# A change to a kernel

A Trainium2 kernel in raw Bass. Each change is traced through the code before it is run; then its result is given, and at the end why.

## The inputs

From the reference program:

~~~python
D_MODEL = 2048
BATCH = 1
SEQ = 256
DEPTH = 1
N_MIXERS = 4
MEM_LEN = 256
RMS_EPS = 1e-6
NEG = -1e30
BIG = 1e30
SSD_EXPAND = 2
SSD_D_INNER = SSD_EXPAND * D_MODEL
SSD_HEAD_DIM = 64
SSD_N_HEADS = SSD_D_INNER // SSD_HEAD_DIM
SSD_N_GROUPS = 8
SSD_HPG = SSD_N_HEADS // SSD_N_GROUPS
SSD_D_STATE = 128
SSD_CONV = 4
SSD_CHUNK = 128
SSD_CONV_DIM = SSD_D_INNER + 2 * SSD_N_GROUPS * SSD_D_STATE
SSD_IN_DIM = SSD_D_INNER + SSD_CONV_DIM + SSD_N_HEADS
NSA_HEAD_DIM = 128
NSA_N_HEADS = D_MODEL // NSA_HEAD_DIM
NSA_KV_GROUPS = 4
NSA_HPG = NSA_N_HEADS // NSA_KV_GROUPS
NSA_KV_DIM = NSA_KV_GROUPS * NSA_HEAD_DIM
NSA_CMP_BLOCK = 32
NSA_CMP_STRIDE = 16
NSA_CMP_HIDDEN = 256
NSA_SLC_BLOCK = 64
NSA_TOPK = 16
NSA_N_LOCAL = 2
NSA_WINDOW = 512
NSA_Q_BLOCK = 64
NSA_WIN_Q_BLOCK = 128
NSA_IN_DIM = NSA_N_HEADS * NSA_HEAD_DIM + 6 * NSA_KV_DIM + 3 * NSA_N_HEADS
SGU_CHUNK = 128
SGU_WIDTH = 2 * D_MODEL
SGU_GROUPS = 8
SGU_GROUP_DIM = SGU_WIDTH // SGU_GROUPS
XA_HEADS = 4
def setup_inputs(seed=0):
    out = dict(first_inputs(seed))
    for name, value in second_inputs(seed + 1).items():
        if name != "x":
            out[name + "_2"] = value
    return out
def setup_inputs(seed=0):
    import zlib
    import numpy as np
    out = dict(_drawn_inputs(seed))
    spreads = {}
    factors = {'ffn_conv_b': 3.42,
     'kv_norm_g_2': 8.0,
     'fgate_b_2': 64.0,
     'norm1_g_2': 5.354,
     'norm2_g_2': 8.0,
     'conv_b_2': 8.0,
     'final_g_2': 7.958}
    for name, (base, spread) in spreads.items():
        noise = np.random.default_rng([zlib.crc32(name.encode()), seed]).standard_normal(out[name].shape)
        drawn = base * np.exp(spread * noise) if base else spread * noise
        out[name] = __import__('jax').numpy.asarray(drawn.astype(out[name].dtype))
    for name, factor in factors.items():
        out[name] = (out[name] * factor).astype(out[name].dtype)
    return out
~~~

## The kernel

This version passes the check below. Parts that the changes do not touch are left out, as marked.

~~~python
from contextlib import ExitStack
import numpy as np
import concourse.bass as bass
from concourse import mybir
F32 = mybir.dt.float32
F32R = mybir.dt.float32r
ALU = mybir.AluOpType
ACT = mybir.ActivationFunctionType
AX_X = mybir.AxisListType.X
P = 128
L = 256
TT = L // P
# ... lines 13 to 15 left out
NB = D // BLK
# ... lines 17 to 23 left out
CONV_CH = (DI + 2 * GROUPS * NST) // P
SSD_TAPS = 4
# ... lines 26 to 28 left out
FC = F // P
FB = F // BLK
FFN_TAPS = 3
# ... lines 32 to 118 left out
    use, n = {}, [0] * 4
    for name, i, b in order:
        use[name, i] = (b, n[b])
# ... lines 122 to 150 left out
def program(nc, I, out):
    with ExitStack() as ctx:
# ... lines 153 to 157 left out
        hT_hi, hT_lo = hT[:, :, 0, :], hT[:, :, 1, :]
# ... lines 159 to 257 left out
        PB = [ctx.enter_context(nc.psum_tensor(f"PB{k}", [P, BLK], F32)) for k in range(4)]
# ... lines 259 to 284 left out
        h_hi_done = sem("h_hi_done")
# ... lines 286 to 326 left out
        def col(name, k):
            return cols[:, bass.ds(k + COLS[name][0], 1)]
# ... lines 329 to 332 left out
        def keys(tt, causal=True):
# ... lines 334 to 358 left out
        def split_count(n, tt, b):
            if n in BY_GROUP:
                return 8 * t_idx(n) + 2 * b + tt + 1
            at = FIRST_TILE_ORDER.index(b) if tt == 0 and n in BY_TILE else b
            return 8 * t_idx(n) + 4 * tt + at + 1
# ... lines 364 to 487 left out
        def _(pool):
# ... lines 489 to 506 left out
            def branch_root(post, scale=None):
# ... lines 508 to 511 left out
                if scale is not None:
                    sc = scale[:, 1:2]
# ... lines 514 to 518 left out
                if scale is not None:
# ... lines 520 to 594 left out
                    n = keys(tt)
                    if i < AH:
                        base, own_part = score[:, tt, 0:n], skew[:, i, (1 + tt) * P - n:(1 + tt) * P][:, ::-1]
                    else:
                        base, own_part = mask[:, tt, 0:n], cum_rows[:, i - AH, 0:n]
                    ins = nc.gpsimd.tensor_tensor(head_bias[i % 2][:, ragged[tt]], base, own_part, ALU.add)
                ins.then_inc(bias_ready, 1)
            pool.wait_ge(skew_landed, 16)
            pool.wait_ge(score_ready, 1)
            in2_full(pool, "values", 3)
            for i in range(AH):
                biases(i)
            pool.wait_ge(bias_ready, AH)
            pool.wait_ge(cum_stored, 16)
            pool.dma_start(cum_rows, bass.AP(cum_d.tensor, 0, [[0, P], [L, BH], [1, L]])).then_inc(cum_landed, 16)
            pool.wait_ge(cum_landed, 16)
            for i in range(AH, MIX):
                biases(i)
            in2_full(pool, "pv", MIX - 1)
            pool.dma_start(xn_big, x_d.rearrange("p (a n) -> p a n", a=TT)).then_inc(x_back, 16)
            inverse_root(N_2)
            pool.wait_ge(ffn_mul, 2 * FB)
            load_gain(I["final_g_2"])
            inverse_root(N_FIN, (0,))
            pool.wait_ge(gain_landed, 64)
            for nb in (0, 1):
                pool.wait_ge(x_new, x_count(5, 1, nb))
                gain_bank(nc.gpsimd, nb).then_inc(gained_early, 1)
            inverse_root(N_FIN, (1,))
        @block.scalar
        def _(act):
            def hi(q, land, j, n=4 * BLK, land_sem=None, first=False):
                act.wait_ge(land_sem or raw_landed[j], land)
                if not first:
                    act.wait_ge(quad_used, q - 3 + j)
                dst, src = (w_hi[:, j, :], raw[:, j, :]) if n == 4 * BLK else (quad(w_hi, j, n), quad(raw, j, n))
                nc.scalar.activation(dst, src, ACT.Copy).then_inc(hi_ready, 1)
            def hi_unit(unit, n=4 * BLK, js=range(4), first=False):
                for j in js:
                    hi(4 * unit, landed(unit), j, n, None, first)
            def hi_bc(g, j):
                act.wait_ge(c_landed[j], g * 16 + 16)
                hi(g * 12 + 4 * U_SSD, g * 48 + landed(U_SSD), j, 2 * NST)
            def evac(q, pair, dst, norm, n=BLK, func=ACT.Copy, c0=0):
                act.wait_ge(rstd_done, nth(norm, TT - 1))
                act.wait_ge(quad_used, q + 4)
                for tt in range(TT):
                    ins = nc.scalar.activation(dst[:, tt, 0:n], PB[2 * pair + tt][:, c0:c0 + n], func, scale=rstd(norm)[:, tt:tt + 1])
                ins.then_inc(proj_evac, 1)
            def square(n, tt, src, scratch):
                nc.scalar.activation(scratch, src, ACT.Square, accum_out=ssq(n)[:, tt:tt + 1]).then_inc(sq_done, 1)
            def h_hi(n, tt, gain, k0, quads=None, banks=range(4)):
                for b in banks:
                    if quads is not None:
                        act.wait_ge(quad_used, quads + b)
                    bank, full, _, uses = h_bank(n, tt, b)
# ... lines 651 to 659 stand in the diff
                for j in js:
                    ready(j)
                    nc.scalar.activation(hT_hi[:, j, :], src[:, j, :], ACT.Copy).then_inc(xs_hi, 1)
            def down_rest(name):
                unit, _, n, src = DOWN[name]
                with nc.scalar.Fori(0, n - 1) as i:
                    for j in range(4):
                        hi(i * 4 + 4 * (unit + 1), i * 16 + landed(unit + 1), j)
                        nc.scalar.activation(hT_hi[:, j, :], chunk(src, i * 4 + (4 + j)), ACT.Copy).then_inc(xs_hi, 1)
            def square_bank(n, tt, nb, src, scratch, each=None):
                k = tt * NB + nb
                ins = nc.scalar.activation(scratch[:, tt, nb * BLK:(nb + 1) * BLK], src, ACT.Square, accum_out=ssq_parts[:, k:k + 1])
                if nb == NB - 1:
                    ins.then_inc(sq_done, 1)
                elif each is not None:
                    ins.then_inc(each, 1)
            def square_sums(post, k, unit, tt, banks=range(NB)):
                for nb in banks:
                    acc_landed(act, k, unit, tt, nb)
                    square_bank(post, tt, nb, acc[tt][nb][:, :], xn_big, bank_squared)
            def square_residual(n, k, tt, scratch):
                for nb in range(NB):
                    act.wait_ge(x_new, x_count(k, tt, nb))
                    square_bank(n, tt, nb, xt[:, tt, nb * BLK:(nb + 1) * BLK], scratch)
            def after_down(unit, post, n, k, gain, k0, scratch=xn_big):
                if post is not None:
                    square_sums(post, k, unit, 0)
                hi_unit(unit, js=(0, 1))
                h_hi(n, 0, gain, k0, None, FIRST_TILE_ORDER[0:1])
                hi_unit(unit, js=(2,))
                if post is not None:
                    square_sums(post, k, unit, 1, (0,))
                act.wait_ge(quad_used, 4 * unit - 1)
                h_hi(n, 0, gain, k0, None, FIRST_TILE_ORDER[1:2])
                if post is not None:
                    square_sums(post, k, unit, 1, (1, 2, 3))
                act.wait_ge(quad_used, 4 * unit)
                h_hi(n, 0, gain, k0, None, FIRST_TILE_ORDER[2:3])
                hi_unit(unit, js=(3,))
                h_hi(n, 0, gain, k0, None, FIRST_TILE_ORDER[3:4])
                square_residual(n, k, 0, scratch)
                h_hi(n, 1, gain, k0, None, (0, 1))
                square_residual(n, k, 1, scratch)
                h_hi(n, 1, gain, k0, None, (2, 3))
            def hi_bcd(j):
                act.wait_ge(c_landed[j], 16)
                act.wait_ge(dt_landed[j], 16)
                hi(4 * U_SSD, landed(U_SSD), j, BCD, None, True)
            load_rows(act, True)
            act.wait_ge(pool_own, 2)
            nc.scalar.activation(mx[:, 0:1], ones[:, 0:1], ACT.Copy)
            for j in range(4):
                hi_bcd(j)
                if j == 0:
                    act.wait_ge(cols_ready, 1)
                for tt in range(TT):
# ... lines 716 to 726 left out
            def decays(g):
                act.wait_ge(diff_ready, g + 1)
                nc.scalar.activation(x[:, 0:2048], x[:, 0:2048], ACT.Exp).then_inc(decay_ready, 1)
            def states_out(uses):
                act.wait_ge(tf[0], uses)
                nc.scalar.activation(states, T[0][:, :], ACT.Copy).then_inc(te[0], 1)
            def y_out(g, after):
                for b in range(2):
                    act.wait_ge(tf[2 + b], after * 2 + tb[2 + b])
                    for c in range(2):
                        k = g * 4 + (2 * b + c)
                        ins = nc.scalar.activation(chunk(bigc, k), T2[2 + b][:, c, :], ACT.Copy, scale=col("ssd_norm_g", k))
                    ins.then_inc(te[2 + b], 1)
            def half_low(q, pair, dst):
                act.wait_ge(quad_used, q)
                for f in range(2):
                    ins = nc.scalar.activation(dst[:, f, :], PB[2 * pair + f][:, L:2 * L], ACT.Copy)
                ins.then_inc(ssd_low, 1)
            def group(g, prev, nxt):
                q = g * 12 + 4 * U_SSD
                land = lambda k: g * 48 + landed(U_SSD + k)
                def hi_next(j):
                    if nxt:
# ... lines 750 to 752 left out
                if prev:
                    for j in range(4):
                        hi(q + 4, land(1), j)
                    half_low(q + 4, 0, u_bc)
                    states_out(t0_states(g - 1) + 1)
                else:
                    hi(q + 4, land(1), 0)
                    for tt in range(TT):
                        square(N_X, tt, xt[:, tt, :], xn_big[:, tt, :])
                    hi(q + 4, land(1), 1)
                    time_steps_out()
                    hi(q + 4, land(1), 2)
                    time_steps_exp()
                    hi(q + 4, land(1), 3)
                    hi(q + 8, land(2), 0)
                    half_low(q + 6, 1, u_xs[:, 0:2, :])
                    act.wait_ge(cols_ready, 2)
                    act.wait_ge(exp_asked, 2)
                    nc.scalar.activation(dte, dte, ACT.Exp).then_inc(exp_done, 1)
                    nc.scalar.activation(eacs, acs[:, 1, :], ACT.Exp).then_inc(exp_done, 1)
                if prev:
                    hi(q + 8, land(2), 0)
                    half_low(q + 6, 1, u_xs[:, 0:2, :])
                hi(q + 8, land(2), 1)
                if prev:
                    act.wait_ge(bc_scaled, g)
                    act.wait_ge(tf[1], t1_from(g - 1) + 1)
                else:
                    act.wait_ge(tf[0], tb[0] + 1)
                for k in range(2):
                    c = g + (32 + 8 * k)
                    ins = nc.scalar.activation(bc[:, k, :], u_bc[:, k, :] if prev else T2[0][:, k, :], ACT.Identity, bias=col("ssd_conv_b", c),
                                               scale=col("ssd_conv_w", c + (SSD_TAPS - 1) * CONV_CH))
                ins.then_inc(bc_tap, 1)
                hi(q + 8, land(2), 2)
                if prev:
                    act.wait_ge(bc_tapped, g)
                else:
                    act.wait_ge(te[0], tb[0] + 1)
                nc.scalar.activation(big[:, 10240:10752], big[:, 10240:10752], ACT.Silu).then_inc(bc_ready, 1)
                if prev:
                    y_out(g - 1, g)
                hi(q + 8, land(2), 3)
                half_low(q + 8, 0, u_xs[:, 2:4, :])
                hi_next(0)
                act.wait_ge(xs_scaled, g + 1)
                for k in range(4):
                    c = g * 4 + k
                    ins = nc.scalar.activation(xc[:, k, :], u_xs[:, k, :], ACT.Identity, bias=col("ssd_conv_b", c),
                                               scale=col("ssd_conv_w", c + (SSD_TAPS - 1) * CONV_CH))
                ins.then_inc(xs_tap, 1)
                if nxt:
                    decays(g)
                    hi_next(1)
                else:
# ... lines 808 to 820 stand in the diff
            group(GROUPS - 1, True, False)
            states_out(t0_states(GROUPS - 1) + 1)
            y_out(GROUPS - 1, GROUPS)
            act.wait_ge(te[3], tb[3] + 2 * GROUPS)
            down_rest("wout")
            after_down(U_XQ, N_P1, N_H1, 1, "norm_pre", KC)
            def hi_mem(b):
                for tt in range(TT):
                    h_hi(N_MEM, tt, "norm_mem", 0, 4 * U_XQ + 1, (b,))
            def square_mem():
                for tt in range(TT):
                    for k, half_ in enumerate(mem_cols[tt]):
                        at = TT * tt + k
                        act.wait_ge(mem_landed[tt], 32)
                        ins = nc.scalar.activation(xn_big[:, tt, k * 1024:(k + 1) * 1024], half_, ACT.Square, accum_out=ssq_parts[:, at:at + 1])
                    ins.then_inc(sq_done, 1)
            for j in range(3):
                hi_unit(U_K, js=(j,))
                hi_mem(j)
            hi_unit(U_K, js=(3,))
            evac(4 * U_XQ, 0, u2[:, 0], N_H1, XW)
            hi_mem(3)
            hi_unit(U_V, js=(0,))
            square_mem()
            hi_unit(U_V, js=(1, 2))
            evac(4 * U_K, 1, u2[:, 1], N_MEM, XW)
            hi_unit(U_V, js=(3,))
            def exps(k, p, src, then, causal=True):
                par = k % 2
                for tt in range(TT):
                    n = keys(tt, causal)
                    ins = nc.scalar.activation(p[par][:, tt, 0:n], src(tt)[:, 0:n], ACT.Exp,
                                               bias=mx[:, 2 * par + tt:2 * par + tt + 1],
                                               accum_out=den[:, 2 * par + tt:2 * par + tt + 1])
                ins.then_inc(then, 1)
            def xa_exps(h):
                act.wait_ge(s_max, h + 1)
                if h >= 2:
                    xa_full(act, h - 2, 2)
                exps(h, prob, lambda tt: T2[2 + h % 2][:, tt, :], te[2 + h % 2], False)
            def prob_out(h):
                b = h % 2
                xa_full(act, b, 2 + h // 2)
                nc.scalar.activation(probT[h], T[b][:, :], ACT.Copy).then_inc(te[b], 1)
            hi_unit(U_XO, js=(0,))
            for h in (0, 1):
                xa_exps(h)
            hi_unit(U_XO, js=(1,))
            for h in (0, 1):
                prob_out(h)
            for h in (2, 3):
                xa_exps(h)
            hi_unit(U_XO, js=(2,))
            evac(4 * U_V, 0, xa_v, N_MEM, XW)
            for h in (2, 3):
# ... lines 876 to 881 left out
            def ffn(n, norm, down_name):
# ... lines 883 to 885 left out
                def conv(i, dst, src, c0, tap):
                    for k in range(4):
                        c = i * 4 + k
                        ins = nc.scalar.activation(dst(c, k), src(k), ACT.Identity, bias=col(cb, c + c0),
                                                   scale=col(cw, c + (c0 + (FFN_TAPS - 1) * 2 * FC)))
                    ins.then_inc(tap, 1)
                def low_out(q, banks, dst):
                    act.wait_ge(quad_used, q + 4)
                    for f in range(4):
                        ins = nc.scalar.activation(dst[:, f, :], banks[f][:, L:2 * L], ACT.Copy)
# ... lines 896 to 913 left out
                def pair(i, first=False, last=False):
# ... lines 915 to 920 left out
                    if first:
                        evac(q, 0, u2[:, 0], norm)
# ... lines 923 to 955 left out
            def unit_low(k, a):
# ... lines 957 to 961 left out
                for f in range(2):
                    ins = nc.scalar.activation(staged(k)[:, 2 * a + f, :], PB[2 * a + f][:, L:2 * L], ACT.Copy)
# ... lines 964 to 970 left out
            def in2_copy(name, i, dst, src, func=ACT.Copy, scale=1.0):
                in2_full(act, name, i)
                nc.scalar.activation(dst, src, func, scale=scale).then_inc(te[in2_bank(name, i)], 1)
# ... lines 974 to 1001 left out
                        hi(4 * U_ODD, 48, j, ODD, odd_landed[j])
                    else:
                        hi_unit(U_IN2 + k + 1, js=(j,))
                    if k in HALVES:
                        if j % 2:
                            unit_low(k, j // 2)
                    elif j == 3:
                        unit_evac(k)
                        if U_IN2 + k == U_ODD:
                            odd_in()
                    attention(4 * k + j)
                    if 4 * k + j == S_FIRST:
                        down_first("wo2", lambda h: in2_taken(act, "pv", h))
            for h in range(MIX - LATE, MIX):
                in2_taken(act, "pv", h)
            down_rest("wo2")
            after_down(U_UP2, None, N_2, 4, "norm2_g_2", 0, tmp_big)
            ffn(2, N_2, "dn2")
            for tt in range(TT):
                square_residual(N_FIN, 5, tt, xn_big)
            act.wait_ge(gained_early, 2)
            act.wait_ge(rstd_done, nth(N_FIN, 1))
            s = slice(0, 2 * BLK)
            nc.scalar.activation(tmp_big[:, 1, s], tmp_big[:, 1, s], ACT.Copy, scale=rstd(N_FIN)[:, 1:2]).then_inc(scaled_out, 1)
            act.wait_ge(scaled_out, 1)
            act.dma_start(out[0, P:2 * P, s], tmp_big[:, 1, s]).then_inc(out_stored, 16)
        @block.tensor
        def _(pe):
            def bank_free(b, uses):
                if not isinstance(uses, int) or uses:
                    pe.wait_ge(te[b], uses)
            def up(q, pair, n, evac_before, after=None, norm=None, inside={}, entry=False):
                def products(j, tt, first=0, last=3, between={}):
                    wh, wl = quad(w_hi, j, n), quad(w_lo, j, n)
                    for c in range(4):
                        k = 4 * j + c
                        for t in tt:
                            o = PB[2 * pair + t][:, 0:n]
                            h, l = (a[:, k, t * P:(t + 1) * P] for a in (hT_hi, hT_lo))
                            nc.tensor.matmul(o, h, wh[:, c, :], start=(j == first and c == 0), stop=False)
                            nc.tensor.matmul(o, h, wl[:, c, :], start=False, stop=False)
                            ins = nc.tensor.matmul(o, l, wh[:, c, :], start=False, stop=(j == last and c == 3))
                            if (c, t) in between:
                                between[c, t]()
                        if c in between:
                            between[c]()
                    return ins
                by_tile = norm is not None and norm[0] in BY_TILE
                def split(tt, j):
                    _, _, empty, uses = h_bank(norm[0], tt, j)
                    pe.wait_ge(empty, uses + 1)
                by_quad = norm is not None and norm[0] in BY_GROUP
                if evac_before is not None:
                    pe.wait_ge(proj_evac, evac_before)
                if by_tile:
                    for j in FIRST_TILE_ORDER:
# ... lines 1058 to 1064 stand in the diff
                        split(0, j)
                    if entry and j == 0:
                        pe.wait_ge(lo_ready, q + 1)
                        products(0, (0,), between={1: inside[0]})
                        split(1, 0)
                        products(0, (1,)).then_inc(quad_used, 1)
                        continue
                    if norm is not None:
                        split(1, j)
                    if not by_tile:
                        pe.wait_ge(lo_ready, q + j + 1)
                    ins = products(j, (1,) if by_tile else (0, 1), between=inside.get(j, {}))
                    ins.then_inc(quad_used, 1)
                    if by_tile and j == 0:
                        norm_transposes(norm[0], norm[1], 1, (2, 3))
                    if after and j in after:
                        after[j]()
            def down(name, plan, then=None):
                unit, xi, n, _ = DOWN[name]
                def tile(j, tt, first, last, banks=range(NB)):
                    h, l = (t[:, j, tt * P:(tt + 1) * P] for t in (hT_hi, hT_lo))
                    for a, w in ((h, w_hi), (h, w_lo), (l, w_hi)):
                        for nb in banks:
                            ins = nc.tensor.matmul(acc[tt][nb][:, :], a, w[:, j, nb * BLK:(nb + 1) * BLK],
                                                   start=(first and j == 0 and a is h and w is w_hi),
                                                   stop=(last and j == 3 and a is l))
                    return ins
                def operands(q, xq, j):
                    pe.wait_ge(xs_lo, xq + j + 1)
                    pe.wait_ge(lo_ready, q + j + 1)
                def first_unit_in_parts(q, xq):
                    for part, (tt, banks, free, hooks) in enumerate(plan):
                        free()
                        for j in range(4):
                            if part == 0:
                                operands(q, xq, j)
                            ins = tile(j, tt, True, False, banks)
                            if part == len(plan) - 1:
                                ins.then_inc(quad_used, 1)
                            if j in hooks:
                                hooks[j]()
                def first_unit(q, xq, last):
                    for tt in range(TT):
                        for part, (banks, free, hooks) in enumerate(plan[tt]):
                            free()
                            for j in range(LAST_QUADS[tt] if last else 4):
                                if tt == 0 and part == 0:
                                    operands(q, xq, j)
                                ins = tile(j, tt, True, last, banks)
                                if tt == 1 and part == len(plan[tt]) - 1:
                                    ins.then_inc(quad_used, 1)
                                if j in hooks:
                                    hooks[j]()
                                if last and tt == 1:
                                    turn_first(j)
# ... lines 1120 to 1131 left out
                def turn_first(at):
                    if then is not None and at in FIRST_TILE_AT:
                        norm_transposes(then, xt, 0, (FIRST_TILE_AT[at],))
# ... lines 1135 to 1164 left out
            def norm_transposes(n, src, tt, banks=range(4)):
                for b in banks:
                    bank, full, empty, uses = h_bank(n, tt, b)
                    if uses:
                        pe.wait_ge(empty, uses)
                    pe.wait_ge(x_new, x_count(BY_TILE.index(n) + 1, tt, max(b, FIRST_TILE_BANK[b]) if tt == 0 else b))
                    for c in range(4):
                        k = 4 * b + c
                        ins = nc.tensor.transpose(bank[:, c * P:(c + 1) * P], src[:, tt, k * P:(k + 1) * P], ident[:, :])
                    ins.then_inc(full, 1)
            def turn_group(n, b):
                for tt in range(TT):
                    bank, full, empty, uses = h_bank(n, tt, b)
# ... lines 1178 to 1183 left out
                    for c in range(4):
                        k = 4 * b + c
                        part = xt[:, tt, k * P:(k + 1) * P] if n == N_X else mem_cols[tt][b // 2][:, k % 8 * P:(k % 8 + 1) * P]
                        ins = nc.tensor.transpose(bank[:, c * P:(c + 1) * P], part, ident[:, :])
# ... lines 1188 to 1237 left out
            def half_unit(q, js, views, pair, after):
                k = 0
                for j in js:
                    wh, wl = views(j)
                    pe.wait_ge(lo_ready, q + j + 1)
                    for c in range(KC // len(js)):
                        both = hT[:, k, :, :].rearrange("p a t -> p (a t)")
                        for f in range(2):
# ... lines 1246 to 1248 left out
                            ins = nc.tensor.matmul(o[:, 0:L], wl[:, c, s], hT_hi[:, k, :], start=False, stop=(k == KC - 1))
# ... lines 1250 to 1372 left out
            def up_turned(q, banks, free, after={}, uses=None):
                for j in range(4):
                    wh, wl = quad(w_hi, j, BLK), quad(w_lo, j, BLK)
                    pe.wait_ge(lo_ready, q + j + 1)
                    for c in range(4):
                        k = 4 * j + c
                        both = hT[:, k, :, :].rearrange("p a t -> p (a t)")
                        for f in range(4):
# ... lines 1381 to 1386 left out
                            ins = nc.tensor.matmul(banks[f][:, 0:L], wl[:, c, s], hT_hi[:, k, :], start=False, stop=(k == KC - 1))
# ... lines 1388 to 1390 left out
            def ffn(n, norm, down_name, done, then):
# ... lines 1392 to 1414 left out
                up(4 * unit, 0, BLK, None, None, (norm, xt))
# ... lines 1416 to 1427 left out
            def turn_unit(k):
                pe.wait_ge(proj_evac, E_IN2 + k)
                for b in range(2):
                    bank = PB[2 * (k % 2) + b]
                    for c in range(2):
                        for tt in range(TT):
                            ins = nc.tensor.transpose(bank[:, c * L + tt * P:c * L + (tt + 1) * P],
# ... lines 1435 to 1537 left out
                        head_values(2 * (f - S_VALUES[0]) + b)
                if f in S_QK:
                    scores(S_QK.index(f))
                if f - 1 in S_QK:
                    mix_turn(S_QK.index(f - 1))
                if f in S_PV:
                    mix_weighted(S_PV.index(f))
            for k, (kind, half_, _) in enumerate(IN2_UNITS):
                hooks = {j: lambda f=4 * k + j: attention(f) for j in range(4)}
                q = 4 * (U_IN2 + k)
                if k in HALVES:
                    for a in range(2):
                        if k > HALVES[0]:
                            pe.wait_ge(in2_joined[a], k - HALVES[0])
                        elif a == 0:
                            pe.wait_ge(turn_taken, 2)
                        else:
                            pe.wait_ge(proj_evac, E_ODD)
                        half_unit(q, (2 * a, 2 * a + 1), lambda j: (wide(w_hi, j), wide(w_lo, j)), a, hooks)
                    continue
                if kind == "bv":
                    pe.wait_ge(in2_joined[half_], len(HALVES))
                up(q, half_ if kind == "bv" else k, ODD if kind == "odd" else BLK, None, hooks, (N_1, xt) if k == 0 else None)
            def late(n):
                return lambda: mix_weighted(MIX - LATE + n)
            down("wo2", [(0, (0, 1), lambda: pe.wait_ge(proj_evac, E_BV), {2: late(0), 3: late(1)}),
                         (0, (2, 3), lambda: pe.wait_ge(proj_evac, E_BV + 1), {0: late(2), 1: late(3)}),
                         (1, range(NB), lambda: banks_free(N_2), {})], N_2)
            ffn(2, N_2, "dn2", "end", None)
        @block.vector
        def _(dve):
            own = Chain(dve, dve_own)
            V = nc.vector
            marks = iter(range(1, idle.shape[1]))
            def signal(semaphore):
                k = next(marks)
                V.memset(idle[:, k:k + 1], 0.0).then_inc(semaphore, 1)
            def lo(q, j, n=4 * BLK):
                dve.wait_ge(hi_ready, q + j + 1)
                dst, src, h = (w_lo[:, j, :], raw[:, j, :], w_hi[:, j, :]) if n == 4 * BLK else \
                    (quad(w_lo, j, n), quad(raw, j, n), quad(w_hi, j, n))
                V.tensor_tensor(dst, src, h.bitcast(F32), ALU.subtract).then_inc(lo_ready, 1)
            def lo_unit(unit, n=4 * BLK, js=range(4)):
                for j in js:
                    lo(4 * unit, j, n)
            def mean(n, tt, width):
                s = ssq(n)[:, tt:tt + 1]
                V.tensor_scalar(s, s, 1.0 / width, EPS, ALU.mult, ALU.add).then_inc(ms_done, 1)
            def means(n, width):
                for tt in range(TT):
                    dve.wait_ge(sq_done, sq_count(n, tt))
                    mean(n, tt, width)
            def bank_sums(n, tt):
                dve.wait_ge(sq_done, sq_count(n, tt))
                own(V.tensor_reduce(ssq(n)[:, tt:tt + 1], ssq_parts[:, tt * NB:(tt + 1) * NB], AX_X, ALU.add))
# ... lines 1593 to 1601 stand in the diff
                    ins.then_inc(empty, 1)
            def down_first(name, js=range(4)):
                _, xi, _, src = DOWN[name]
                for j in js:
                    dve.wait_ge(xs_hi, xi + j + 1)
                    V.tensor_tensor(hT_lo[:, j, :], src[:, j, :], hT_hi[:, j, :].bitcast(F32), ALU.subtract).then_inc(xs_lo, 1)
            def down_rest(name):
                unit, xi, n, src = DOWN[name]
                with V.Fori(0, n - 1) as i:
                    for j in range(4):
                        lo(i * 4 + 4 * (unit + 1), j)
                        dve.wait_ge(xs_hi, i * 4 + (xi + 4 + j + 1))
                        V.tensor_tensor(hT_lo[:, j, :], chunk(src, i * 4 + (4 + j)), hT_hi[:, j, :].bitcast(F32), ALU.subtract)\
                            .then_inc(xs_lo, 1)
            def branch_mean(post, tt, scale):
                s1 = ssq(post)[:, tt:tt + 1]
                bank_sums(post, tt)
                if scale is not None:
                    own(V.tensor_tensor(s1, s1, scale[:, tt:tt + 1], ALU.mult))
                    own(V.tensor_tensor(s1, s1, scale[:, tt:tt + 1], ALU.mult))
                mean(post, tt, D)
            def branch_scaled(post, tt, k, banks):
                dve.wait_ge(gain_landed, 16 * k)
                marks = []
                for nb in banks:
                    s = slice(nb * BLK, (nb + 1) * BLK)
                    if nb == NB - 1:
                        dve.wait_ge(sq_done, sq_count(post, tt))
                    else:
                        dve.wait_ge(bank_squared, ((k - 1) * TT + tt) * (NB - 1) + nb + 1)
                    marks.append(own.mark(V.tensor_tensor(tmp_big[:, tt, s], acc[tt][nb][:, :], u[:, s], ALU.mult)))
                return marks
            def branch_added(post, tt, scale, marks, third=None):
                r1 = rstd(post)[:, tt:tt + 1]
                dve.wait_ge(rstd_done, nth(post, tt))
                if scale is not None and tt == 0:
                    own(V.tensor_tensor(r1, r1, scale[:, tt:tt + 1], ALU.mult))
                for nb in range(NB):
                    s = slice(nb * BLK, (nb + 1) * BLK)
                    dve.wait_ge(dve_own, marks[nb])
                    V.scalar_tensor_tensor(xt[:, tt, s], tmp_big[:, tt, s], r1, xt[:, tt, s], ALU.mult, ALU.add).then_inc(x_new, 1)
                    if third is not None and nb == 2:
                        third()
            def product_added(tt, k, unit, src, third=None):
                for nb in range(NB):
                    s = slice(nb * BLK, (nb + 1) * BLK)
                    acc_landed(dve, k, unit, tt, nb)
                    V.tensor_tensor(xt[:, tt, s], acc[tt][nb][:, :], src[:, tt, s], ALU.add).then_inc(x_new, 1)
                    if third is not None and nb == 2:
                        third()
            def after_down(unit, k, post, scale, n, gain, k0):
                def scaled(tt, banks):
                    return [] if post is None else branch_scaled(post, tt, k, banks)
                def added(tt, marks, third=None):
                    if post is None:
                        product_added(tt, k, unit, xn_big, third)
                    else:
                        branch_added(post, tt, scale, marks, third)
                marks = scaled(0, range(NB))
                if post is not None:
                    branch_mean(post, 0, scale)
                added(0, marks)
                lo_unit(unit, js=(0, 1))
                h_lo(n, 0, gain, k0, FIRST_TILE_ORDER[0:1])
# ... lines 1666 to 1675 stand in the diff
                    bank_sums(n, tt)
                    mean(n, tt, D)
            def softplus(tmp, ask):
                terms = 7
                own(V.tensor_scalar(tmp[1], tmp[0], 0.0, None, ALU.max))
                V.scalar_tensor_tensor(tmp[2], tmp[0], -1.0, tmp[0], ALU.mult, ALU.min).then_inc(exp_asked, 1)
                dve.wait_ge(exp_done, ask)
                own(V.tensor_scalar(tmp[3], tmp[2], 2.0, None, ALU.add))
                own(V.reciprocal(tmp[4], tmp[3]))
                own(V.tensor_tensor(tmp[5], tmp[2], tmp[4], ALU.mult))
                own(V.tensor_tensor(tmp[6], tmp[5], tmp[5], ALU.mult))
                own(V.tensor_scalar(tmp[7], tmp[6], 1.0 / (2 * terms + 1), None, ALU.mult))
                for k in range(terms - 1, 0, -1):
                    own(V.scalar_tensor_tensor(tmp[7], tmp[7], 1.0 / (2 * k + 1), tmp[6], ALU.add, ALU.mult))
                own(V.scalar_tensor_tensor(tmp[7], tmp[7], 1.0, tmp[5], ALU.add, ALU.mult))
                own(V.scalar_tensor_tensor(tmp[0], tmp[7], 2.0, tmp[1], ALU.mult, ALU.add))
            def tap(dst, src, shift, w):
                return V.scalar_tensor_tensor(dst[:, shift:L], src[:, 0:L - shift], w, dst[:, shift:L], ALU.mult, ALU.add)
            dve.wait_ge(tf[2], 1)
            V.tensor_copy(cols[:, 0:FIRST_ROWS], T[2][:, 0:FIRST_ROWS]).then_inc(te[2], 1)
            dve.wait_ge(te[2], 1)
            signal(cols_ready)
            for j in range(4):
                lo_unit(U_SSD, BCD, (j,))
                for tt in range(TT):
                    h_lo(N_X, tt, "norm_pre", 0, (j,))
            def other_cols():
                dve.wait_ge(tf[2], TB["params"][2] + 1)
                V.tensor_copy(cols[:, FIRST_ROWS:P], T[2][:, FIRST_ROWS:P]).then_inc(te[2], 1)
                for b in range(2):
                    dve.wait_ge(tf[b], TB["params"][b] + 1)
                    c0 = P + b * BLK
                    n = min(BLK, NCOL - c0)
                    V.tensor_copy(cols[:, c0:c0 + n], T[b][:, 0:n]).then_inc(te[b], 1)
                dve.wait_ge(te[1], TB["params"][1] + 1)
                signal(cols_ready)
            def time_steps():
                dve.wait_ge(proj_evac, E_DT)
                dve.wait_ge(small_landed, 48)
                own(V.memset(yssq[:, 0, :], 0.0))
                dve.wait_ge(rstd_done, nth(N_X, TT - 1))
                for tt in range(TT):
                    V.tensor_scalar(ssd_diag[:, tt, :], ident[:, :], rstd(N_X)[:, tt:tt + 1], None, ALU.mult)
                t0 = sp_tmp[0].rearrange("p (a h) -> p a h", a=TT)
                own(V.tensor_tensor(t0, t0, dt_bias.unsqueeze(1).broadcast_to([P, TT, HEADS]), ALU.add))
                softplus(sp_tmp, 2)
                own(V.tensor_copy(vb[:, 0:128], sp_tmp[0]))
                V.scalar_tensor_tensor(da, dt, -1.0, a_log.unsqueeze(1).broadcast_to([P, TT, HEADS]), ALU.mult, ALU.mult)\
                    .then_inc(da_ready, 1)
            def sums():
                dve.wait_ge(tf[2], TB["dt"][2] + 1)
                own(V.tensor_copy(vb[:, 256:384], T[2][:, 0:128]))
                own(V.tensor_copy(rstd_row, T[2][:, L:2 * L]))
                own(V.tensor_tensor(dte, T[2][:, 128:192], acs[:, 0, :], ALU.subtract))
                signal(te[2])
                signal(exp_asked)
# ... lines 1732 to 1754 left out
            def bc_taps(g, prev):
                dve.wait_ge(bc_tap, g + 1)
                for t in range(SSD_TAPS - 2, -1, -1):
                    for k in range(2):
                        ins = tap(bc[:, k, :], u_bc[:, k, :] if prev else T2[0][:, k, :], SSD_TAPS - 1 - t,
                                  col("ssd_conv_w", g + (32 + 8 * k + t * CONV_CH)))
# ... lines 1761 to 1763 left out
            def xs_taps(g):
                dve.wait_ge(xs_tap, g + 1)
                for t in range(SSD_TAPS - 2, -1, -1):
                    for k in range(4):
                        ins = tap(xc[:, k, :], u_xs[:, k, :], SSD_TAPS - 1 - t, col("ssd_conv_w", g * 4 + (k + t * CONV_CH)))
# ... lines 1769 to 1813 left out
            def group(g, prev, nxt):
                q = g * 12 + 4 * U_SSD
                def lo_next(j):
                    if nxt:
# ... lines 1818 to 1848 left out
                if not nxt:
# ... lines 1850 to 1852 left out
                if nxt:
# ... lines 1854 to 1880 left out
            def xa_turned(use, dst, scale):
                for b in range(2):
                    xa_full(dve, b, use)
                    V.tensor_scalar(dst[:, 2 * b:2 * b + 2, :], T2[b], scale, None, ALU.mult).then_inc(te[b], 1)
# ... lines 1885 to 1929 left out
            def ffn(n, norm, down_name):
                unit, _, tb, cw, cb = FFN[n]
                m0, u0 = (n - 1) * FB, (n - 1) * (2 * FB - 1)
                def spread_rstd():
                    dve.wait_ge(rstd_done, nth(norm, TT - 1))
                    for tt in range(TT):
                        ins = V.tensor_scalar(rstd_diag[:, tt, :], ident[:, :], rstd(norm)[:, tt:tt + 1], None, ALU.mult)
# ... lines 1937 to 1941 left out
                def scaled(dst):
                    V.tensor_tensor(dst, dst, rstd_row.unsqueeze(1).broadcast_to([P, 4, L]), ALU.mult).then_inc(up_ready, 1)
                def gate_taps(i, first):
                    dve.wait_ge(gate_tap, i + (m0 + 1))
                    src = (lambda k: PB[2 + k // 2][:, (k % 2) * L:(k % 2 + 1) * L]) if first else (lambda k: gate_u[:, k, :])
                    for t in range(FFN_TAPS - 2, -1, -1):
                        for k in range(4):
                            ins = tap(chunk(bigc, i * 4 + k), src(k), FFN_TAPS - 1 - t, col(cw, i * 4 + (k + t * 2 * FC)))
# ... lines 1950 to 1952 left out
                def val_taps(i):
                    dve.wait_ge(val_tap, i + (m0 + 1))
                    for t in range(FFN_TAPS - 2, -1, -1):
                        for k in range(4):
                            ins = tap(vbc[:, k, :], val_u[:, k, :], FFN_TAPS - 1 - t, col(cw, i * 4 + (k + FC + t * 2 * FC)))
# ... lines 1958 to 1966 left out
                def pair(i, first=False, last=False):
# ... lines 1968 to 1972 left out
                    else:
                        joined(i * 2 + u0, PB, gate_u, lambda f: gate_bank_taken)
                        dve.wait_ge(gate_bank_taken, i * 4 + 4 * ((n - 1) * (FB - 1)))
                        scaled(gate_u)
# ... lines 1977 to 1988 left out
                    scaled(val_u)
# ... lines 1990 to 2210 left out
~~~

## The check

Each version is built for the chip and then run in the instruction-level simulator with its race detector on. The run must end, and the outputs must be finite and agree with the reference within bounds. A version can fail by a data race, a semaphore race, a deadlock, NaN or inf, wrong values, a read of memory that it has not written, or a refusal by the build. The simulator fills memory that was never written with NaN and refuses most reads of bytes that still belong to an earlier tile.

## Change 1, to the kernel above

~~~diff
--- before.py
+++ after.py
@@ -651,9 +651,8 @@
                     act.wait_ge(full, uses + 1)
                     for c in range(4):
                         k = 4 * b + c
-                        ins = nc.scalar.activation(hT_hi[:, k, tt * P:(tt + 1) * P], bank[:, c * P:(c + 1) * P], ACT.Copy,
-                                                   scale=col(gain, k0 + k))
-                    ins.then_inc(h_hi_done, 1)
+                        nc.scalar.activation(hT_hi[:, k, tt * P:(tt + 1) * P], bank[:, c * P:(c + 1) * P], ACT.Copy,
+                                             scale=col(gain, k0 + k)).then_inc(h_hi_done, 1)
             def down_first(name, ready, js=range(4)):
                 unit, _, _, src = DOWN[name]
                 act.wait_ge(quad_used, 4 * unit - 3)
@@ -808,13 +807,14 @@
                     down_first("wout", lambda j: act.wait_ge(te[3], tb[3] + 2))
                     hi_next(1)
                     hi_next(2)
-                    decays(g)
                 act.wait_ge(xs_tapped, g + 1)
                 nc.scalar.activation(big[:, 9216:10240], big[:, 9216:10240], ACT.Silu).then_inc(xc_ready, 1)
                 if nxt:
                     hi_next(2)
                 hi_next(3)
                 evac(q + 8, 1, zs, N_X, BLK, ACT.Silu)
+                if not nxt:
+                    decays(g)
             group(0, False, True)
             with nc.scalar.Fori(1, GROUPS - 1) as g:
                 group(g, True, True)
@@ -1058,7 +1058,7 @@
                         split(0, j)
                         pe.wait_ge(lo_ready, q + j + 1)
                         products(j, (0,), FIRST_TILE_ORDER[0], FIRST_TILE_ORDER[3],
-                                 {1 + b: lambda b=b: norm_transposes(norm[0], norm[1], 1, (b,)) for b in range(2)}
+                                 {b: lambda b=b: norm_transposes(norm[0], norm[1], 1, (b,)) for b in range(2)}
                                  if j == FIRST_TILE_ORDER[3] else {})
                 for j in range(4):
                     if by_quad:
@@ -1593,9 +1593,9 @@
             def h_lo(n, tt, gain, k0, banks=range(4)):
                 for b in banks:
                     bank, _, empty, _ = h_bank(n, tt, b)
-                    dve.wait_ge(h_hi_done, split_count(n, tt, b))
                     for c in range(4):
                         k = 4 * b + c
+                        dve.wait_ge(h_hi_done, 4 * split_count(n, tt, b) + (c - 3))
                         s = slice(tt * P, (tt + 1) * P)
                         ins = V.scalar_tensor_tensor(hT_lo[:, k, s], bank[:, c * P:(c + 1) * P], col(gain, k0 + k),
                                                      hT_hi[:, k, s].bitcast(F32), ALU.mult, ALU.subtract)
@@ -1666,10 +1666,11 @@
                 marks = scaled(1, (0,))
                 lo_unit(unit, js=(2,))
                 h_lo(n, 0, gain, k0, FIRST_TILE_ORDER[1:2])
-                marks += scaled(1, (1, 2, 3))
+                marks += scaled(1, (1, 2))
                 h_lo(n, 0, gain, k0, FIRST_TILE_ORDER[2:3])
                 lo_unit(unit, js=(3,))
                 h_lo(n, 0, gain, k0, FIRST_TILE_ORDER[3:4])
+                marks += scaled(1, (3,))
                 added(1, marks, lambda: h_lo(n, 1, gain, k0, (0,)))
                 h_lo(n, 1, gain, k0, (1, 2, 3))
                 for tt in range(TT):
~~~

### Trace

1. The hunks, in order.
- Hunk 1, ScalarE `h_hi`: `h_hi_done` is incremented by each of the four copies from `bank` into `hT_hi`, no longer once per bank.
- Hunk 2, ScalarE `group`: for the last group `decays(g)` moves behind the `Silu`, `hi_next(3)` and `evac(q + 8, 1, zs, ...)`; touches `x[:, 0:2048]`, `diff_ready`, `decay_ready`, `xc_ready`, `proj_evac`.
- Hunk 3, TensorE `up`: the `norm_transposes` of tile 1, banks 0 and 1, move from after chunks c = 1, 2 to after c = 0, 1; touches `full`, `empty`, `x_new`.
- Hunk 4, VectorE `h_lo`: the wait on `h_hi_done` moves into the c loop, with value `4 * split_count(n, tt, b) + (c - 3)`.
- Hunk 5, VectorE `after_down`: `scaled(1, (3,))` moves behind `h_lo` of the last first-tile bank; touches `acc[1][3]`, `tmp_big`, `sq_done`, `marks`.

2. Counts for hunks 1 and 4. Take S = `split_count(n, tt, b)`, the number of banks finished including this one. The banks before it give 4(S−1) increments, and copy c raises the count to 4(S−1)+c+1 = 4S+c−3. That equals the new wait.
- First bank, a `BY_GROUP` norm with `t_idx` 0, b = 0, tt = 0: S = 1, waits 1, 2, 3, 4.
- b = 0, tt = 1: S = 2, waits 5 to 8.
- b = 3, tt = 1: S = 8, waits 29 to 32.
- Next norm, `t_idx` 1, first bank: S = 9, waits 33 to 36.

Only ScalarE increments `h_hi_done` in the printed lines, and the Trainium skill (PSUM — Partial Sum Buffer) states that the ScalarE queue is strict FIFO and that an increment attached to an engine instruction fires on its completion. So each wait names one copy. Every value is reached, since ScalarE's four copies wait only on `full`. The largest value depends on the number of norms, which is left out.

3. The SBUF side. VectorE reads `hT_hi[:, k, s]` with k = 4b + c and the same token slice that copy c writes. The wait 4S+c−3 is that copy's completion, so the read-after-write on `hT_hi` is ordered. TensorE reads `hT_hi` after `split`, which waits on `empty`. `empty` comes from VectorE's c = 3 instruction, behind wait 4S, so all four ScalarE copies are done by then, and the refill of `bank` behind `pe.wait_ge(empty, uses)` is ordered too.

4. The PSUM side. Is `bank` one PSUM bank? `norm_transposes` and `turn_group` write it with `nc.tensor.transpose(bank[:, c * P:(c + 1) * P], ...)`, and TensorE writes only PSUM. `h_bank` is left out, but four slices of 128 fp32 columns are 512 values, 2048 bytes per partition, the size of one bank and the handle is named a bank. All 128 partitions are used, so every slice spans all four quadrants.

5. Who reads that bank, and when? ScalarE reads `bank[:, c * P:(c + 1) * P]` for c = 0..3 back to back after `act.wait_ge(full, uses + 1)`. VectorE reads the same slices as the first input of `scalar_tensor_tensor`. Before the change VectorE waited for S banks, so all four ScalarE reads had ended. Now, for the first bank, VectorE's c = 0 instruction waits for `h_hi_done >= 1` only:
- VectorE reads columns 0..127 while ScalarE may read 128..255, 256..383 or 384..511.
- VectorE c = 1 (wait 2) reads 128..255 against ScalarE's c = 2 and 3.
- VectorE c = 2 (wait 3) reads 256..383 against ScalarE's c = 3.

Does any line hold ScalarE's copy 1 back until VectorE's read 0 ends? No wait stands inside the c loop of `h_hi`; `empty` is incremented only after c = 3 and is waited on by TensorE. Does any line hold VectorE back longer? In the opening loop VectorE runs `lo_unit(U_SSD, BCD, (j,))`, whose `hi_ready` wait is met by `hi_bcd(j)`, which ScalarE issues before the `tt` loop; the body of that loop is left out. In `after_down` the lines are printed: `lo_unit(unit, js=(0, 1))` waits for `hi_unit(unit, js=(0, 1))`, which ScalarE issues before `h_hi(n, 0, gain, k0, None, FIRST_TILE_ORDER[0:1])`. So VectorE enters `h_lo` with only the new wait between it and the bank.

The same PSUM page of the Trainium skill states that two engines on one bank and quadrant at once raise a collision, a ScalarE read with a VectorE read included, and at disjoint columns too. The reads of VectorE c and ScalarE c+1..3 are unordered on one bank: a bank conflict, on every bank that `h_lo` handles, from the first `h_lo(N_X, 0, "norm_pre", 0, (0,))` on.

6. Hunk 2. `decays` waits on `diff_ready >= g + 1` and increments `decay_ready`; counts are unchanged, with g = `GROUPS - 1`. It now stands behind `xs_tapped >= g + 1`, `raw_landed[3]` (the wait of `hi_next(3)` on SP's load, itself behind VectorE's `lo_ready`), `rstd_done` and `quad_used >= q + 12`. A cycle would need VectorE or TensorE to wait on `decay_ready` for this group before producing those. The VectorE and TensorE `group` bodies are left out. In the groups with `nxt`, `decays` comes before the same waits, so those groups give no evidence either way. The Exp works in place on `x` and its consumers wait on `decay_ready`, so a later issue opens no new race in the printed lines. Any hang here would come at the last group, long after step 5.

7. Hunk 3. Keys 0 and 1 are plain integers, matched by `if c in between`. The transposes keep their own waits: `pe.wait_ge(empty, uses)` and `pe.wait_ge(x_new, x_count(..., 1, b))`. `x_new` for tile 1 comes from `added(1, ...)`, which VectorE reaches after `h_lo` of the four first-tile banks; these depend on transposes already issued, as `split(0, j)` has passed. The remaining chunks of `products` produce nothing that VectorE needs first. The stall comes one chunk earlier and resolves.

8. Hunk 5. `marks` still collects banks 0, then 1, 2, then 3, so `marks[nb]` keeps its order. The read of `acc[1][3]` now comes later. If the fourth first-tile bank or `PB[2 * pair]` aliases `acc[1][3]`, TensorE could overwrite it first; `h_bank`, `acc` and `FIRST_TILE_BANK` are left out. The wait `sq_done >= sq_count(post, 1)` is met by `square_sums(post, k, unit, 1, (1, 2, 3))`, which ScalarE issues before the third and fourth `h_hi`, so no cycle forms there. One ordering changes: `h_lo` of `FIRST_TILE_ORDER[2:3]` no longer follows that `sq_done` wait, yet it still follows ScalarE's later copy through `h_hi_done`.

9. Weighing. The semaphore arithmetic is right and `hT_hi` stays ordered. The unordered ScalarE and VectorE reads of one PSUM bank are structural and are met at the first norm of the kernel. The possible hang of step 6 and the possible alias of step 8 rest on unseen lines and come later. The forecast is a data race in the form of a PSUM bank conflict.

Verdict before the run: it fails with a data race (chance of passing: 14 in 100).

### Result

The version failed with a data race.

~~~text
PsumBankConflict: PSUM bank conflict (core 0): DVE READ(T0) and the earlier Activation READ(T0) both use PSUM bank 4, partitions 0-31, and nothing orders them: the earlier instruction is Activation instruction #8 and engine DVE is only synchronized with Activation instructions through #5.
Prior Instruction I-958 : ACT Activation out=[dt.float32r@hT_set+1536:[[8192, 128], [1, 128]]] in=[dt.float32@T0_set+384:[[512, 128], [1, 128]], 0, dt.float32@cols_set+3:[[1072, 128], [1, 1]], 0] func=ActivationFunctionType.Copy  update:S[h_hi_done]++1
Current Instruction I-10104 : DVE TensorScalarPtr wait:S[h_hi_done]>=1 out=[dt.float32r@hT_set+256:[[8192, 128], [1, 128]]] in=[dt.float32@T0_set:[[512, 128], [1, 128]], dt.float32@cols_set:[[1072, 128], [1, 1]], dt.float32@hT_set:[[8192, 128], [1, 128]]] op0=AluOpType.mult reverse0=False op1=AluOpType.subtract reverse1=False apply_transpose=False is_tensor_scalar_addr=False is_scalar_tensor_tensor=True is_tensor_tensor_scan=False negate_second_output=False 
  F
~~~

## Trying a fix

Step 5 found this: `DVE` with `h_hi_done>=1` reads `T0` while Activation #8, copy c = 3 at `T0_set+384`, is unordered on bank 4; synchronization ends at #5. The message's tail is cut. VectorE's first read must wait for all four copies: 4S, before the loop.

~~~diff
--- before.py
+++ after.py
@@ -1594,7 +1594,7 @@
                 for b in banks:
                     bank, _, empty, _ = h_bank(n, tt, b)
+                    dve.wait_ge(h_hi_done, 4 * split_count(n, tt, b))
                     for c in range(4):
                         k = 4 * b + c
-                        dve.wait_ge(h_hi_done, 4 * split_count(n, tt, b) + (c - 3))
                         s = slice(tt * P, (tt + 1) * P)
                         ins = V.scalar_tensor_tensor(hT_lo[:, k, s], bank[:, c * P:(c + 1) * P], col(gain, k0 + k),
~~~

The wait 4S is met by copy c = 3 of the same bank, so all four ScalarE reads end before VectorE's first read; the per-copy increments stay. The count is reachable, since ScalarE's copies do not wait for this `h_lo`. The early stop may have hidden a hang at the last group's moved `decays` or an alias of `acc[1][3]`; both rest on left-out lines, so a pass is likely but not certain. Chance of passing: 70 in 100.

The patched version passed the check.

The run confirms that waiting for 4S before the c loop removes the bank conflict, and no hang or second race showed behind it; the patched version was not run on a chip. The patch cures the fault. It gives up the overlap of the two engines inside one bank, so the increments of copies c = 0..2 release no wait of `h_lo` by themselves. The other hunks ran together, and no run tested one of them alone.

## Why change 1 failed

The rule that decides the case is the one that step 5 takes from the Trainium skill (PSUM — Partial Sum Buffer). Before the change, one increment after the fourth copy and one wait before VectorE's c loop kept the two engines' reads apart. A chip would be harmed where the reads overlap: that page reports status 1004 and wrong read data (not run for this kernel).

The trace in hindsight. The forecast was right, and step 5 decided it.

Two statements are false. Step 2, "wait only on `full`": `h_hi` also waits on `quad_used` when `quads` is given, as in `hi_mem`. Step 8, "One ordering changes": `lo_unit(unit, js=(3,))` and `h_lo` of `FIRST_TILE_ORDER[3:4]` also move ahead of that `sq_done` wait.

Step 4 rested on the left-out `h_bank`; the message confirms one bank for `T0`. Steps 6 and 8 left doubts that rested on left-out lines. The patched version keeps the moved `decays(g)`, the earlier transposes of step 7 and the later `scaled(1, (3,))`, and it passed: together they neither hang nor race in the simulator.

To carry over. When a change turns a per-bank wait between two engines into a per-slice wait, check whether both can then access the same PSUM bank in the same quadrant at once, reads included. Ordering the SBUF result slice by slice does not order one engine's read of a slice against the other engine's reads of later slices of that bank.
